# A change to a kernel

A Trainium2 kernel in Tile. Each change is traced through the code before it is run; then its result is given, and at the end why.

## The inputs

From the reference program:

~~~python
D_MODEL = 1024
BATCH = 1
SEQ = 1024
DEPTH = 1
DEC_BATCH = 8
DEC_SEQ = 4
PAST_LEN = 4096
PAGE_SIZE = 128
GROUP_WIDTH = D_MODEL // 2
MIX_WIDTH = 4 * GROUP_WIDTH
CONV_W = 4
GDN_HEADS = 4
GDN_DK = GROUP_WIDTH // GDN_HEADS
GDN_DV = GDN_DK
GDN_CHUNK = 64
SSD_HEADS = 8
SSD_P = GROUP_WIDTH // SSD_HEADS
SSD_GROUPS = 2
SSD_N = 64
SSD_CHUNK = 64
FOX_HEADS = 8
FOX_DH = GROUP_WIDTH // FOX_HEADS
FOX_BLOCK = 128
MEM_LEN = 256
MEM_HEADS = 4
MEM_DH = GROUP_WIDTH // MEM_HEADS
GDN_QKV = 3 * GROUP_WIDTH
SSD_XBC = GROUP_WIDTH + 2 * SSD_GROUPS * SSD_N
FOX_QKV = 3 * GROUP_WIDTH
IN_SPLITS = (GDN_QKV, GDN_HEADS, GDN_HEADS, GROUP_WIDTH,
             SSD_XBC, SSD_HEADS, GROUP_WIDTH,
             FOX_QKV, FOX_HEADS, GROUP_WIDTH,
             GROUP_WIDTH, GROUP_WIDTH)
N_IN = sum(IN_SPLITS)
DEEPNORM_ALPHA = (2 * DEPTH) ** 0.25
DEEPNORM_BETA = (8 * DEPTH) ** -0.25
EPS = 1e-6
NEG_BIG = -1e30
kernel_name = "hymba_gdn_ssd_fox_memory_deepnorm_step"
~~~

The reference program's inputs, by name, type and shape:

~~~text
x_prompt: float32 [1, 1024, 1024]
x_sample: float32 [8, 4, 1024]
state_gdn_conv: float32 [1, 8, 3, 1536]
state_gdn: float32 [1, 8, 4, 128, 128]
state_ssd_conv: float32 [1, 8, 3, 768]
state_ssd: float32 [1, 8, 8, 64, 64]
cache_fox_k: float32 [1, 320, 128, 8, 64]
cache_fox_v: float32 [1, 320, 128, 8, 64]
cache_fox_logf: float32 [1, 320, 128, 8]
cache_mem_k: float32 [1, 8, 256, 4, 128]
cache_mem_v: float32 [1, 8, 256, 4, 128]
page_table: int32 [8, 32]
mem_prompt: float32 [1, 256, 1024]
w_in: float32 [1, 1024, 6424]
gdn_conv_w: float32 [1, 4, 1536]
gdn_conv_b: float32 [1, 1536]
gdn_a_log: float32 [1, 4]
gdn_dt_bias: float32 [1, 4]
gdn_norm_w: float32 [1, 128]
ssd_conv_w: float32 [1, 4, 768]
ssd_conv_b: float32 [1, 768]
ssd_a_log: float32 [1, 8]
ssd_dt_bias: float32 [1, 8]
ssd_d: float32 [1, 8]
ssd_norm_w: float32 [1, 512]
fox_f_bias: float32 [1, 8]
w_mem_kv: float32 [1, 1024, 1024]
w_out: float32 [1, 2048, 1024]
ln_g: float32 [1, 1024]
ln_b: float32 [1, 1024]
~~~

## The kernel

This version passes the check below. Parts that the changes do not touch are left out, as marked.

~~~python
from contextlib import ExitStack, nullcontext
import numpy as np
import concourse.bacc as bacc
import concourse.bass as bass
import concourse.tile as tile
from concourse import mybir
from concourse.bass_utils import run_bass_kernel_spmd
F32 = mybir.dt.float32
F32R = mybir.dt.float32r
BF16 = mybir.dt.bfloat16
I32 = mybir.dt.int32
U32 = mybir.dt.uint32
# ... lines 13 to 15 left out
PSUM = bass.MemoryType.PSUM
DRAM = bass.MemoryType.DRAM
T = 1024
# ... lines 19 to 21 left out
KD = 8
JW = 352
# ... lines 24 to 34 left out
NM, NF = 2, 2
KC = 2
NA, NW = 2, 2
KO = (8, 0)
MARK = (0, 0, 1, 1, 2, 2, 3, 3, 4, 4)
_C = {}
def _const_packs():
# ... lines 42 to 51 left out
    sb = p // 4 == f // 4
# ... lines 53 to 107 left out
def run(gen):
    for _ in gen:
        pass
# ... lines 111 to 133 left out
def _bc(ap, n):
    s = list(ap.shape)
    return ap.unsqueeze(len(s)).to_broadcast(s + [n])
class K:
    def __init__(self, tc, I, O, ctx):
        self.tc, self.nc, self.I, self.O, self.ctx = tc, tc.nc, I, O, ctx
# ... lines 140 to 145 left out
    def c(self, name, rows=128):
        pk, a, b = _C[name]
        return self.C[pk][:rows, a:b]
    def load_const(self, pk, pool, eng=None):
# ... lines 150 to 152 left out
    def pool(self, name, bufs=1, space=None, ctx=None, side=None):
        kw = {"reuse_waits": "tile"} if space is None else {"space": space}
        if side:
            kw["side"] = side
        return (ctx or self.ctx).enter_context(self.tc.tile_pool(name=name, bufs=bufs, **kw))
    def g(self, name):
        pool, tag, bufs = self.bank[_TAG[name]]
        return pool.tile([128, 512], F32, tag=tag, name=name, bufs=bufs)
    def psum(self, name, ctx, side=None, **tags):
        kw = {"side": side} if side else {}
        pool = ctx.enter_context(self.tc.tile_pool(name=name, bufs=1, space=PSUM, reuse_waits="tile", **kw))
        for t, n in tags.items():
            self.bank[t] = (pool, t, n)
    def copy(self, out, in_, eng=None):
        if eng is None:
            eng = "sv"[self.n_evac % 2]
            self.n_evac += 1
        if eng == "s":
            self.nc.scalar.copy(out, in_)
        else:
            self.nc.vector.tensor_copy(out, in_)
    def tr(self, out, in_, n=128):
        self.nc.tensor.transpose(out, in_, self.c("ident", n)[:, :n])
    def setup(self):
        nc, I = self.nc, self.I
        cp = self.cp = self.pool("const")
        dr = self.dr = self.pool("dram", space=DRAM)
        self.bank = {}
# ... lines 181 to 184 left out
        self.pv = cp.tile([128, 95], F32, name="pv")
# ... lines 186 to 203 left out
        self.mixD = [d(f"mixD{g}", 128, 4, T) for g in range(4)]
# ... lines 205 to 208 left out
        nc, I = self.nc, self.I
# ... lines 210 to 217 left out
    def start(self, mem):
# ... lines 219 to 221 left out
        W, rows, P = [], [], [[self.g(f"i{3 * t + j}")[:, :JW] for j in range(3)] for t in range(2)]
# ... lines 223 to 225 left out
        for k in range(KD):
            r = self.row_tile("xr")[:, :TT]
            if k == 0:
                w0 = self.I["w_in"][_TILES["cq0"]]
                wr = self.row_tile("mrow")[:, :KD * 128].rearrange("p (k c) -> p k c", k=KD)
                W.append([self.mx.tile([128, KD, 128], F32R, tag="m" + p, name="m" + p, bufs=NM) for p in "hl"])
# ... lines 232 to 269 left out
        return self.st.tile([128, UW], dtype, tag="row", name=name, bufs=self.nrow)
# ... lines 271 to 281 left out
        (eng or self.se).tensor_tensor(out=l, in0=r, in1=h.bitcast(F32), op=ALU.subtract)
# ... lines 283 to 299 left out
    def projt(self, name, evac, W=None):
# ... lines 301 to 314 left out
    def small(self):
# ... lines 316 to 326 left out
        bias = self.sv[:, 0:20]
# ... lines 328 to 358 left out
        mr = w.tile([128, 20], F32, tag="mr", name="mr", bufs=1)
# ... lines 360 to 366 left out
        gam = self.gam = cp.tile([128, 9, 20], F32, name="gam")
# ... lines 368 to 370 left out
        E = w.tile([128, 8, 8], F32, tag="E", name="E", bufs=1)
# ... lines 372 to 378 left out
        p2 = self.g("cs2")
# ... lines 380 to 415 left out
    def row(self, c, out, eng=None):
        return (eng or self.nc.sync).dma_start(out, self.gS[8 * c:8 * c + 8, :].rearrange("n t -> (n t)").unsqueeze(0).to_broadcast([128, T]))
    def fox_qk(self, which, hp, W=None, done=None):
# ... lines 419 to 460 left out
    def fox(self, hp, ended):
# ... lines 462 to 465 left out
        for h2 in range(2):
            hd = 2 * hp + h2
            a = slice(64 * h2, 64 * h2 + 64)
            q1, k1, k2 = (fx.tile([128, T], F32R, tag=n, name=n, bufs=2) for n in ("q1", "k1", "k2"))
# ... lines 470 to 482 left out
            for m in range(4):
                pair = (2 * m, 2 * m + 1)
                mns, Ss = {}, {}
                for qt in pair:
# ... lines 487 to 489 left out
                    for i, (c0, c1) in enumerate(ch):
                        p = self.g("fs")
                        S = Ss[qt, i] = fx.tile([128, 512], F32, tag="S", name="S", bufs=4)
                        w = c1 - c0
                        w2 = max(w, 256)
                        last = c1 == n
# ... lines 496 to 499 left out
                        nc.vector.tensor_tensor_reduce(out=S[:, :w], in0=p[:, :w], in1=cB[:, c0:c1], op0=ALU.add, op1=ALU.min,
                                                       scale=1.0, scalar=3e38, accum_out=mn[:, i:i + 1])
# ... lines 502 to 509 left out
                for i in range(len(ch)):
                    nb = {qt: min(4, qt + 1 - 4 * i) for qt in pair}
# ... lines 512 to 544 left out
            rr = fx.tile([128, 512], F32, tag="S", name="rr", bufs=4)
# ... lines 546 to 553 left out
    def decode(self):
        nc, I, dp = self.nc, self.I, self.dp
# ... lines 556 to 572 left out
        for gr in range(2):
            ix = dp.tile([128, 32], I32, tag="ix", name="ix", bufs=2)
            nc.scalar.dma_start(ix, I["pt"][4 * gr:4 * gr + 4, :].unsqueeze(1).to_broadcast([4, 32, 32]))
            nc.vector.tensor_scalar(out=ix, in0=ix, scalar1=8.0, scalar2=self.c("hcol"), op0=ALU.mult, op1=ALU.add)
            st = [None, None, None, dp.tile([128, 512], F32, name=f"Oacc{gr}")]
            for j in range(32):
# ... lines 579 to 581 left out
                cb = dp.tile([128, 128], F32, tag="cb", name="cb", bufs=3)
                nc.vector.tensor_tensor_scan(out=cb, data0=lf, data1=self.zcol.to_broadcast([128, 128]),
                                             initial=0.0 if j == 0 else st[2], op0=ALU.add, op1=ALU.add)
                st[2] = cb[:, 127:128]
                kv = [self.page(gr * 4 + b, j) for b in range(4)]
                self.decode_block(QD, gr, st, cb, 128, lambda hp, b: kv[b][:, hp * 128:(hp + 1) * 128], lambda b: kv[b][:, 512:1024])
                yield
            last = dp.tile([128, 1], F32, name=f"last{gr}")
            nc.vector.tensor_copy(last, st[2])
            cb = dp.tile([128, NS], F32, name=f"cnew{gr}")
            nc.vector.scalar_tensor_tensor(out=cb, in0=cn, scalar=last, in1=self.c(f"dnew{gr}"), op0=ALU.add, op1=ALU.add)
            state.append((st, cb))
        for gr in range(2):
            st, cb = state[gr]
            self.decode_block(QD, gr, st, cb, NS, lambda hp, b: self.ks[:, hp, :], lambda b: self.vs)
# ... lines 597 to 600 left out
            nc.vector.scalar_tensor_tensor(out=w.rearrange("p (h d) -> p h d", d=64), in0=w.rearrange("p (h d) -> p h d", d=64),
                                           scalar=r1, in1=_bc(self.c("dmask"), 64), op0=ALU.mult, op1=ALU.mult)
# ... lines 603 to 606 left out
            self.tr(p[:, 0:128], o2.rearrange("p a d -> p (a d)"))
            pv = p[:, 0:128].rearrange("p (b h t) -> p h b t", b=4, h=8)
            for hp in range(4):
                for h2 in range(2):
                    r = slice(64 * h2, 64 * h2 + 64)
                    c = slice(16 * gr, 16 * gr + 16)
                    nc.vector.tensor_tensor(out=self.ms[r, 8 + hp, c].rearrange("p (b t) -> p b t", t=4), in0=pv[r, 2 * hp + h2],
                                            in1=self.gs[r, 8 + hp, c].rearrange("p (b t) -> p b t", t=4), op=ALU.mult)
            yield
    def decode_block(self, QD, gr, st, cb, n, key, value):
# ... lines 617 to 623 left out
        S = dp.tile([128, 128], F32, tag="dS", name="dS", bufs=3)
        mb = dp.tile([128, 4], F32, tag="dmb", name="dmb", bufs=6)
        nc.vector.tensor_tensor_reduce(out=S[:, 0:n], in0=ps[:, 0:n], in1=cb, op0=ALU.add, op1=ALU.min, scale=1.0, scalar=3e38,
                                       accum_out=mb[:, 0:1])
        if m is not None:
            nc.vector.tensor_tensor(out=mb[:, 0:1], in0=mb[:, 0:1], in1=m, op=ALU.min)
            nc.scalar.activation(out=mb[:, 1:2], in_=m, func=AF.Exp, scale=-1.0, bias=mb[:, 0:1])
        nc.scalar.activation(out=S[:, 0:n], in_=S[:, 0:n], func=AF.Exp, scale=-1.0, bias=mb[:, 0:1], accum_out=mb[:, 2:3])
# ... lines 632 to 635 left out
        self.tr(pt[:n, 0:128], S[:, 0:n])
        P = dp.tile([128, 128], F32, tag="dP", name="dP", bufs=3)
        nc.scalar.copy(P[:n], pt[:n, 0:128])
# ... lines 639 to 646 left out
    def page(self, b, j):
        nc = self.nc
        t = self.dp.tile([128, 1024], F32, tag="pg", name="pg", bufs=self.npg)
        after = self.tc.issue_after(self.pages[-4].ins) if len(self.pages) >= 4 else nullcontext()
# ... lines 651 to 654 left out
    def mem(self):
# ... lines 656 to 659 left out
        for a in range(2):
# ... lines 661 to 663 left out
            nc.scalar.copy(h[:, k, :], r)
            nc.vector.tensor_tensor(out=l[:, k, :], in0=r, in1=h[:, k, :].bitcast(F32), op=ALU.subtract)
        W = [self.load_w(self.I["w_mem"][0], mem=True)]
        yield
        for i in range(8):
            if i < 7:
                W.append(self.load_w(self.I["w_mem"][i + 1], mem=True))
            t = mx.tile([128, 256], F32, tag="mt", name="mt", bufs=2)
            yield from self.proj_g(None, lambda j, o, ps: self.copy(t, ps), xh=h, xl=l, width=256, jw=256,
                                   W=W[i])
# ... lines 674 to 676 left out
            else:
                nc.scalar.dma_start(O["mvT"][:, i - 4, :], t)
                p = self.g("mv")
                for m in range(2):
                    self.tr(p[:, m * 128:(m + 1) * 128], t[:, m * 128:(m + 1) * 128])
                t = mx.tile([128, 256], F32, tag="mt", name="mvt", bufs=2)
                self.copy(t, p[:, 0:256])
# ... lines 684 to 695 left out
    def cross(self, h):
# ... lines 697 to 707 left out
        for a in range(2):
            PT = dm.tile([128, 2, 512], F32, tag="PT", name="PT", bufs=2)
            for b2 in range(2):
# ... lines 711 to 716 left out
                P = dm.tile([128, 512], F32, tag="P", name="P", bufs=2)
                for b in range(2):
                    n = 4 * a + 2 * b2 + b
                    s = slice(b * 256, (b + 1) * 256)
                    nc.scalar.activation(out=P[:, s], in_=p[:, s], func=AF.Exp, scale=-1.0, bias=mn[:, b:b + 1], accum_out=rs[:, n:n + 1])
                pT = self.g("cT")
                for m in range(2):
                    for b in range(2):
                        self.tr(pT[:, (2 * m + b) * 128:(2 * m + b + 1) * 128], P[:, b * 256 + m * 128:b * 256 + (m + 1) * 128])
                self.copy(PT[:, :, b2 * 256:(b2 + 1) * 256], pT.rearrange("p (m c) -> p m c", m=2))
# ... lines 727 to 734 left out
        for a in range(2):
            p = self.g("cr")
            for b in range(4):
                n = 4 * a + b
                self.tr(p[:, b * 128:(b + 1) * 128], rs[:, n:n + 1].to_broadcast([128, 128]))
            s = slice(512 * a, 512 * a + 512)
            nc.vector.tensor_tensor(out=g2[:, s], in0=p, in1=g2[:, s], op=ALU.mult)
        nc.scalar.dma_start(self.mixD[3][:, h, :], g2)
    def bexpand(self, pool, src, name, tag, eng, bufs=1):
# ... lines 744 to 746 left out
        for b in range(8):
            eng.tensor_copy(t[:, b, :, 4 * b:4 * b + 4], src[:, :, 4 * b:4 * b + 4])
        return t
    def cross_sample(self):
        nc, dm, I = self.nc, self.dm, self.I
# ... lines 752 to 761 left out
        P = dm.tile([128, 512], F32, tag="P", name="xP", bufs=2)
        nc.vector.tensor_reduce(out=mn, in_=ps[:, 0:256], axis=AX.X, op=ALU.min)
        nc.scalar.activation(out=P[:, 0:256], in_=ps[:, 0:256], func=AF.Exp, scale=-1.0, bias=mn, accum_out=rs)
# ... lines 765 to 767 left out
        for m in range(2):
            self.tr(pT[:, m * 128:(m + 1) * 128], P[:, m * 128:(m + 1) * 128])
# ... lines 770 to 780 left out
        on = dm.tile([128, 128], F32, name="xon")
        nc.vector.tensor_scalar(out=on, in0=o[:, 0:128], scalar1=rs, scalar2=None, op0=ALU.mult)
        p = self.g("zot")
        self.tr(p[:, 0:128], on)
        nc.vector.tensor_tensor(out=self.ms[:, 12:16, :], in0=p[:, 0:128].rearrange("p (h i) -> p h i", h=4), in1=self.gs[:, 12:16, :], op=ALU.mult)
    def conv(self, name, ct, sample, done):
# ... lines 787 to 791 left out
        def ev(j, o, ps):
            m = min(JW, T - o)
            self.copy(u[:, 3 + o:3 + o + m], ps[:, :m], "s")
            if m < JW:
                self.copy(us[:, :, 3:7], ps[:, m:].rearrange("p (b t) -> p b t", t=4), "s")
# ... lines 797 to 801 left out
        nc.scalar.activation(out=y, in_=u[:, 0:CWD], func=AF.Identity, scale=w[:, 0:1], bias=w[:, 4:5])
# ... lines 803 to 812 left out
    def gdn_chunks(self, h, q, k, v):
# ... lines 814 to 820 left out
                nc.tensor.matmul(p[:, c:c + 1], lhsT=j[:, b * 128:(b + 1) * 128], rhs=self.c("one"), start=True, stop=True)
        nc.vector.tensor_copy(self.ssq[:, h, :], p[:, 0:8])
        for n2 in range(4):
# ... lines 824 to 827 left out
            gB, E, ET = two("ggB"), two("gE"), two("gET")
            nc.scalar.dma_start(gB, self.gS[8 * h + 2 * n2:8 * h + 2 * n2 + 2, :].unsqueeze(0).to_broadcast([128, 2, 128]))
            nc.vector.tensor_tensor(out=E, in0=gB, in1=_bc(self.gam[:, c2, h], 128), op=ALU.subtract)
            nc.vector.tensor_scalar(out=ET, in0=E, scalar1=0.0, scalar2=None, op0=ALU.min)
            nc.vector.tensor_scalar(out=E, in0=E, scalar1=0.0, scalar2=None, op0=ALU.max)
            nc.scalar.activation(out=E, in_=E, func=AF.Exp, scale=-1.0)
            nc.scalar.activation(out=ET, in_=ET, func=AF.Exp)
            nc.gpsimd.tensor_tensor(out=E, in0=E, in1=self.c("mstrict").unsqueeze(1).to_broadcast([128, 2, 128]), op=ALU.mult)
            nc.gpsimd.tensor_tensor(out=ET, in0=ET, in1=self.c("mincl").unsqueeze(1).to_broadcast([128, 2, 128]), op=ALU.mult)
            nc.scalar.activation(out=gB, in_=gB, func=AF.Exp)
# ... lines 838 to 840 left out
            for b in range(2):
                s = slice((2 * n2 + b) * 128, (2 * n2 + b + 1) * 128)
                self.tr(p[:, b * 128:(b + 1) * 128], k[:, s])
                self.tr(p[:, 256 + b * 128:256 + (b + 1) * 128], v[:, s])
# ... lines 845 to 857 left out
            nc.vector.tensor_tensor(out=Kp, in0=kv[:, 0], in1=_bc(sc[:, 4, :], 128), op=ALU.mult)
            nc.vector.tensor_tensor(out=Kt, in0=kv[:, 0], in1=_bc(etl, 128), op=ALU.mult)
            for b in range(2):
                nc.scalar.activation(out=Vp[:, b, :], in_=kv[:, 1, b, :], func=AF.Copy, scale=sc[:, 2, b:b + 1])
# ... lines 862 to 864 left out
            for b in range(2):
                s = slice((2 * n2 + b) * 128, (2 * n2 + b + 1) * 128)
                for i, t in enumerate((q, k)):
                    nc.tensor.matmul(p[:, i * 256 + b * 128:i * 256 + (b + 1) * 128], lhsT=k[:, s], rhs=t[:, s], start=True, stop=True)
            for b in range(2):
                nc.vector.scalar_tensor_tensor(out=E[:, b, :], in0=p[:, 256 + b * 128:256 + (b + 1) * 128], scalar=sc[:, 3, b:b + 1],
                                               in1=E[:, b, :], op0=ALU.mult, op1=ALU.mult)
            nc.vector.tensor_tensor(out=ET, in0=p[:, 0:256].rearrange("p (b i) -> p b i", b=2), in1=ET, op=ALU.mult)
            nc.scalar.dma_start(D["A"][:, c2, :], E)
            nc.scalar.dma_start(D["QK"][:, c2, :], ET)
            yield
        L, X, W = (st.tile([64, 16, 16], F32, tag=f"g{n}", name=f"g{n}", bufs=1) for n in "LXW")
# ... lines 877 to 880 left out
        for i in range(1, 16):
            nc.vector.tensor_tensor(out=W[:, 0:i, 0:i], in0=L[:, i:i + 1, 0:i].to_broadcast([64, i, i]),
                                    in1=X[:, 0:i, 0:i].rearrange("p j k -> p k j"), op=ALU.mult)
            nc.vector.tensor_reduce(out=X[:, i, 0:i], in_=W[:, 0:i, 0:i], axis=AX.X, op=ALU.add, negate=True)
        nc.scalar.dma_start(self.dX[h], X)
        yield
    def gdn(self):
        nc, w = self.nc, {}
# ... lines 889 to 895 stand in the diff
        for i in range(8):
            nxt = {}
            solve = self.gdn_solve(i + 1, nxt) if i < 7 else iter(())
            for n, _ in enumerate(self.gdn_scan(i, w)):
                next(solve, None), next(solve, None)
                if n == 1 and i < 7:
                    self.gdn_loads(i + 1)
                yield
            run(solve)
# ... lines 905 to 919 left out
    def big(self, name, src=None, eng=None):
        t = self.ga.tile([128, 4, 128], F32, tag=name, name=name, bufs=NBIG.get(name, 1))
        if src is not None:
            (eng or self.nc.sync).dma_start(t, src)
        return t
    def gdn_solve(self, i, w):
# ... lines 926 to 928 left out
        eng = nc.gpsimd if i == 0 else nc.sync
# ... lines 930 to 935 left out
        A, DT = big("A", D["A"], eng), big("DT")
# ... lines 937 to 940 left out
        for q in Q:
            nc.vector.tensor_tensor(out=AL[q], in0=A[q, :, q], in1=self.c("low")[q].unsqueeze(1).to_broadcast([32, N, 32]), op=ALU.mult)
        p = self.g("lp")
        for n in range(N):
            for i, q in enumerate(Q):
                nc.tensor.matmul(p[q, n * 16:(n + 1) * 16], lhsT=AL[q, n, :], rhs=DT1[q, n, 16:32], start=True, stop=True, tile_position=(32 * i, 32 * i))
        nc.scalar.copy(fl(P1), p[:, 0:N * 16])
        yield
        p = self.g("lt")
        for n in range(N):
            for i, q in enumerate(Q):
                nc.tensor.matmul(p[q, n * 16:(n + 1) * 16], lhsT=D0[q, n, :], rhs=P1[q, n, :], start=True, stop=True, tile_position=(32 * i, 32 * i))
        nc.vector.tensor_tensor(out=DT1[:, :, 16:32], in0=DT1[:, :, 16:32], in1=p[:, 0:N * 16].rearrange("p (n c) -> p n c", n=N), op=ALU.subtract)
# ... lines 954 to 966 left out
        for i in (0, 2):
            nc.scalar.copy(fl(P3[Q[i]]), p[Q[i], 0:N * 32])
# ... lines 969 to 982 left out
        nc.scalar.copy(fl(P2), p[0:64, 0:N * 64])
# ... lines 984 to 989 left out
        Vp, Kp = big("Vp", D["Vp"], eng), big("Kp", D["Kp"], eng)
        w["wv"], w["wk"] = big("wv"), big("wkT")
        for name, e in (("wv", "v"), ("wk", "s")):
# ... lines 993 to 996 left out
            self.copy(fl(w[name]), p, e)
            yield
    def gdn_scan(self, i, w):
# ... lines 1000 to 1004 left out
            self.S = ga.tile([128, 128], F32, tag="S", name="S", bufs=2)
        S, wv, wkT = self.S, w["wv"], w["wk"]
        g2 = g2.rearrange("p n c -> p (n c)")
        so = ga.tile([128, N], F32, tag="so", name="so", bufs=2)
        for n in range(N):
# ... lines 1010 to 1014 left out
            else:
                nc.tensor.matmul(p[:, 0:128], lhsT=wkT[:, n, :], rhs=S, start=True, stop=True)
                nc.vector.tensor_tensor(out=u, in0=wv[:, n, :], in1=p[:, 0:128], op=ALU.subtract)
            po = p[:, 256:384]
            with self.tc.issue_after(nc.tensor.matmul(p[:, 128:256], lhsT=Kt[:, n, :], rhs=u, start=True, stop=True).ins):
# ... lines 1020 to 1033 left out
        nc.vector.tensor_tensor(out=wv, in0=wv, in1=_bc(r, 128), op=ALU.mult)
        p = self.g("sot")
        for n in range(N):
            self.tr(p[:, n * 128:(n + 1) * 128], wv[:, n, :])
        nc.vector.scalar_tensor_tensor(out=g2, in0=p, scalar=self.cw[:, 90:91], in1=g2, op0=ALU.mult, op1=ALU.mult)
        nc.scalar.dma_start(self.mixD[0][:, h, 512 * a:512 * a + 512], g2)
# ... lines 1040 to 1047 left out
    def gdn_sample(self):
# ... lines 1049 to 1053 left out
        for i, s in enumerate((self.beta, self.eg, self.etl, self.gam)):
# ... lines 1055 to 1058 left out
        nc.vector.tensor_tensor(out=t4, in0=p[:, 0:16].rearrange("p (a b) -> p a b", b=4),
                                in1=self.c("hmask").unsqueeze(1).to_broadcast([128, 4, 4]), op=ALU.mult)
# ... lines 1061 to 1063 left out
        for i, s in enumerate((qT, kT, vT)):
            self.tr(p[:, i * 128:(i + 1) * 128], s)
# ... lines 1066 to 1081 left out
        self.tr(p[:, 0:128], rw[:, 3:4].to_broadcast([128, 128]))
        E, ET, qd = sq("xE"), sq("xET"), sq("xqd")
        nc.vector.tensor_scalar(out=E, in0=p[:, 0:128], scalar1=rw[:, 3:4], scalar2=0.0, op0=ALU.subtract, op1=ALU.max)
        nc.vector.tensor_scalar(out=ET, in0=p[:, 0:128], scalar1=rw[:, 3:4], scalar2=0.0, op0=ALU.subtract, op1=ALU.min)
        nc.scalar.activation(out=E, in_=E, func=AF.Exp, scale=-1.0)
        nc.scalar.activation(out=ET, in_=ET, func=AF.Exp)
        nc.scalar.activation(out=j, in_=p[:, 0:128], func=AF.Exp)
        nc.vector.tensor_tensor(out=E, in0=E, in1=self.c("smstrict"), op=ALU.mult)
# ... lines 1090 to 1095 left out
        nc.vector.scalar_tensor_tensor(out=A, in0=p[:, 0:128], scalar=sc[:, 3:4], in1=E, op0=ALU.mult, op1=ALU.mult)
        nc.vector.tensor_tensor(out=QK, in0=p[:, 128:256], in1=ET, op=ALU.mult)
        p = self.g("xat")
        self.tr(p[:, 0:128], A)
        AT, IA, XT = sq("xAT"), sq("xIA"), sq("xXT")
        nc.vector.tensor_copy(AT, p[:, 0:128])
        nc.vector.tensor_tensor(out=IA, in0=self.c("ident"), in1=p[:, 0:128], op=ALU.subtract)
        p = self.g("xa2")
        nc.tensor.matmul(p[:, 0:128], lhsT=AT, rhs=A, start=True, stop=True)
        nc.vector.tensor_tensor(out=AT, in0=self.c("ident"), in1=p[:, 0:128], op=ALU.add)
# ... lines 1106 to 1129 left out
        nc.vector.tensor_tensor(out=u, in0=wv, in1=p[:, 0:128], op=ALU.subtract)
# ... lines 1131 to 1134 left out
        nc.vector.tensor_tensor(out=uM, in0=u.unsqueeze(1).to_broadcast([128, 8, 128]), in1=_bc(self.c("bmask"), 128), op=ALU.mult)
        for h in range(4):
            nc.gpsimd.tensor_tensor(out=St[h], in0=St[h], in1=_bc(self.cdS[:, :, h], 128), op=ALU.mult)
        for h2 in (0, 2):
            for a in range(2):
                P = [self.g("xsu") for _ in range(2)]
# ... lines 1141 to 1152 left out
        on = sq("xon")
        nc.vector.tensor_scalar(out=on, in0=o, scalar1=r, scalar2=None, op0=ALU.mult)
        p = self.g("xot")
        self.tr(p[:, 0:128], on)
        nc.vector.scalar_tensor_tensor(out=self.ms[:, 0:4, :], in0=p[:, 0:128].rearrange("p (h i) -> p h i", h=4), scalar=self.cw[:, 90:91],
                                       in1=self.gs[:, 0:4, :], op0=ALU.mult, op1=ALU.mult)
    def ssd_finish(self, y, gate, rows):
        nc, sb = self.nc, self.sb2
        nc.vector.tensor_tensor(out=y, in0=y, in1=gate, op=ALU.mult)
        j = sb.tile([128, 512], BF16, tag="bj", name="bj", bufs=1)
        so = sb.tile([128, 1], F32, tag="bso", name="bso", bufs=2)
        nc.scalar.activation(out=j[:rows], in_=y, func=AF.Square, accum_out=so[:rows])
        r = sb.tile([128, 1], F32, tag="br", name="br", bufs=2)
        nc.vector.tensor_scalar(out=so[:rows], in0=so[:rows], scalar1=1.0 / 512, scalar2=4 * EPS, op0=ALU.mult, op1=ALU.add)
        nc.gpsimd.tensor_tensor(out=r[:rows], in0=so[:rows], in1=self.c("mhalf", rows)[:, 0:1], op=ALU.pow)
        nc.vector.tensor_scalar(out=y, in0=y, scalar1=r[:rows], scalar2=None, op0=ALU.mult)
    def ssd(self):
        nc, sb = self.nc, self.sb2
        h = sb.tile([128, 4, 64], F32, name="hst")
        nc.gpsimd.memset(h, 0.0)
        cd = sb.tile([128, 8, 4], F32, name="hcd")
# ... lines 1174 to 1182 stand in the diff
            s = slice(n * 128, (n + 1) * 128)
            E = sb.tile([128, 8, 128], F32, tag="bE", name="bE", bufs=2)
            nc.sync.dma_start(E, gam8[n, 4:12, :].unsqueeze(0).to_broadcast([128, 8, 128]))
            bx = sb.tile([128, 6, 128], F32, tag="bx", name="bx", bufs=2)
# ... lines 1187 to 1195 stand in the diff
            xdt = sb.tile([128, 8, 64], F32, tag="xdt", name="xdt", bufs=2)
            xtl = sb.tile([128, 8, 64], F32, tag="xtl", name="xtl", bufs=1)
            nc.vector.tensor_tensor(out=xdt, in0=v3(p), in1=_bc(self.dt[:, n, :], 64), op=ALU.mult)
# ... lines 1199 to 1219 stand in the diff
            Y = [self.g("by") for _ in range(2)]
            for k in range(4):
                for g in range(2):
                    q, c = 64 * (k % 2), 128 * (k // 2)
                    nc.tensor.matmul(Y[g][q:q + 64, c:c + 128], lhsT=xdt[:, 4 * g + k, :], rhs=E[:, 4 * g + k, :],
                                     start=(k < 2), stop=(n == 0 and k > 1), tile_position=(0, q))
            if n:
                for k in range(4):
                    for g in range(2):
                        q, c = 64 * (k % 2), 128 * (k // 2)
                        nc.tensor.matmul(Y[g][q:q + 64, c:c + 128], lhsT=h[G[g], k, :], rhs=Cg[G[g], k, :],
                                         start=False, stop=(k > 1), tile_position=(64 * g, q))
            y = sb.tile([128, 4, 128], F32, tag="by", name="by", bufs=2)
            for i in range(4):
                nc.vector.scalar_tensor_tensor(out=y[:, i, :], in0=bx[:, i, :], scalar=self.Dc[:, i:i + 1],
                                               in1=Y[i // 2][:, 128 * (i % 2):128 * (i % 2) + 128], op0=ALU.mult, op1=ALU.add)
            ph = self.g("bh")
            for g in range(2):
                nc.tensor.matmul(ph[G[g], 0:256], lhsT=bt[:, G[g]], rhs=xtl[:, 4 * g:4 * g + 4, :], start=True, stop=True, tile_position=(0, 64 * g))
            if n:
                nc.gpsimd.tensor_tensor(out=h, in0=h, in1=_bc(cd[:, n, :], 64), op=ALU.mult)
            nc.vector.tensor_tensor(out=h, in0=h, in1=ph[:, 0:256].rearrange("p (h c) -> p h c", h=4), op=ALU.add)
            nc.vector.tensor_tensor(out=y, in0=y, in1=gt, op=ALU.mult)
            j = sb.tile([128, 4, 128], F32, tag="bj", name="bj", bufs=1)
            nc.scalar.activation(out=j, in_=y, func=AF.Square)
            j2 = sb.tile([128, 128], F32, tag="bj2", name="bj2", bufs=1)
            nc.vector.tensor_reduce(out=j2, in_=j.rearrange("p i t -> p t i"), axis=AX.X, op=ALU.add)
            p = self.g("bq")
            nc.tensor.matmul(p[:, 0:1], lhsT=j2, rhs=self.c("one"), start=True, stop=True)
# ... lines 1249 to 1255 stand in the diff
    def ssd_sample(self):
        nc, sb = self.nc, self.sb2
        v3 = lambda t: t.rearrange("p (h c) -> p h c", h=8)
        xs = self.bs
        p = self.g("yt")
        for i in range(4):
            self.tr(p[:NS, i * 128:(i + 1) * 128], xs[:, i, :])
        R = slice(0, NS)
        xdt, xD, xtl = (sb.tile([128, 8, 64], F32, tag=t, name="s" + t, bufs=2 if t != "xtl" else 1) for t in ("xdt", "xD", "xtl"))
        nc.vector.tensor_tensor(out=xdt[R], in0=v3(p[:NS]), in1=_bc(self.dt[:NS, 8, :], 64), op=ALU.mult)
        nc.vector.tensor_tensor(out=xD[R], in0=v3(p[:NS]), in1=_bc(self.sv[:NS, 32:40], 64), op=ALU.mult)
        nc.vector.tensor_tensor(out=xtl[R], in0=xdt[R], in1=_bc(self.etl[:NS, 8, 4:12], 64), op=ALU.mult)
        cz = sb.tile([128, 2, NS], F32, name="scz")
        nc.vector.memset(cz, 0.0)
        for g in range(2):
            r = slice(64 * g, 64 * g + 64)
            nc.vector.tensor_copy(cz[r, g, :], xs[r, 5, :])
        CM = sb.tile([128, 8, 2, NS], F32, name="sCM")
# ... lines 1274 to 1279 left out
        self.tr(p[:NS, 0:128], xs[:, 4, :])
        nc.tensor.matmul(p[:NS, 128:192], lhsT=xs[:, 4, :], rhs=cz.rearrange("p g i -> p (g i)"), start=True, stop=True)
        BM = sb.tile([NS, 8, 128], F32, name="sBM")
        nc.vector.tensor_tensor(out=BM, in0=p[:NS, 0:128].unsqueeze(1).to_broadcast([NS, 8, 128]), in1=_bc(self.c("bmask", NS), 128), op=ALU.mult)
        cb = sb.tile([NS, 2, NS], F32, name="scb")
        nc.vector.tensor_tensor(out=cb, in0=p[:NS, 128:192].rearrange("p (g i) -> p g i", g=2),
                                in1=self.c("smincl", NS)[:, 0:NS].unsqueeze(1).to_broadcast([NS, 2, NS]), op=ALU.mult)
        p = self.g("yge")
        for hh in range(8):
            self.tr(p[:NS, hh * NS:(hh + 1) * NS], self.gam[:NS, 8, 4 + hh:5 + hh].to_broadcast([NS, NS]), NS)
        E = sb.tile([NS, 8, NS], F32, name="sE")
        nc.vector.tensor_tensor(out=E, in0=p[:NS, 0:256].rearrange("p (h i) -> p h i", h=8), in1=_bc(self.gam[:NS, 8, 4:12], NS), op=ALU.subtract)
        nc.vector.tensor_scalar(out=E, in0=E, scalar1=0.0, scalar2=None, op0=ALU.min)
        nc.scalar.activation(out=E, in_=E, func=AF.Exp)
        for g in range(2):
            nc.vector.tensor_tensor(out=E[:, 4 * g:4 * g + 4, :], in0=E[:, 4 * g:4 * g + 4, :], in1=cb[:, g:g + 1, :].to_broadcast([NS, 4, NS]), op=ALU.mult)
        py = self.g("yy")
        for hh in range(8):
            nc.tensor.matmul(py[:NS, hh * 64:(hh + 1) * 64], lhsT=E[:, hh, :], rhs=xdt[R, hh, :], start=True, stop=True)
        y = sb.tile([128, 8, 64], F32, tag="by", name="sy", bufs=2)
        nc.vector.tensor_tensor(out=y[R], in0=v3(py[:NS]), in1=xD[R], op=ALU.add)
        cd = sb.tile([128, 8, 4], F32, name="scd")
        for g in range(2):
            r = slice(64 * g, 64 * g + 64)
# ... lines 1304 to 1310 stand in the diff
                                 start=(b2 == 0 and b == 0), stop=(b2 == 3 and b == 1))
            pu = self.g("yu")
            for b in range(2):
                for g in range(2):
                    nc.tensor.matmul(pu[64 * g:64 * g + 64, b * 256:(b + 1) * 256], lhsT=BM[:, 2 * b2 + b, 64 * g:64 * g + 64],
                                     rhs=xtl[R, 4 * g:4 * g + 4, :].rearrange("p h c -> p (h c)"), start=True, stop=True, tile_position=(0, 64 * g))
            hv = hs.rearrange("p b (h c) -> p b h c", h=4)
            for b in range(2):
                nc.vector.tensor_tensor(out=hv[:, b], in0=hv[:, b], in1=_bc(cd[:, 2 * b2 + b, :], 64), op=ALU.mult)
            hf = hs.rearrange("p b c -> p (b c)")
            nc.vector.tensor_tensor(out=hf, in0=hf, in1=pu, op=ALU.add)
            nc.scalar.dma_start(self.O["sss"][:, 2 * b2:2 * b2 + 2, :], hs)
        t = sb.tile([128, 8, 64], F32, tag="xD", name="syt", bufs=2)
        for g in range(2):
            q = slice(4 * g, 4 * g + 4)
            nc.vector.tensor_tensor(out=t[R, q, :], in0=pi[NS * g:NS * g + NS, 0:256].rearrange("p (h c) -> p h c", h=4), in1=_bc(self.eg[:NS, 8, 4 + 4 * g:8 + 4 * g], 64), op=ALU.mult)
        nc.vector.tensor_tensor(out=y[R], in0=y[R], in1=t[R], op=ALU.add)
        yf = y[R].rearrange("p h c -> p (h c)")
        p = self.g("ygs")
        for i in range(4):
            self.tr(p[:NS, i * 128:(i + 1) * 128], self.gs[:, 4 + i, :])
        self.ssd_finish(yf, p[:NS], NS)
        p = self.g("yo")
# ... lines 1334 to 1349 stand in the diff
        nc = self.nc
        if first:
            self.accs = self.ow.tile([128, 1024], F32, name="accs")
        for a in range(2):
            s = slice(512 * a, 512 * a + 512)
            p = self.g("op")
            for k in range(4):
                q = 32 * k
                nc.tensor.matmul(p[q:q + 32, :], lhsT=self.ms[:, k0 + k, :], rhs=W[k][1][:, s], start=True, stop=True, tile_position=(0, q))
            if first:
                nc.scalar.copy(self.accs[:, s], p)
            else:
                nc.vector.tensor_tensor(out=self.accs[:, s], in0=self.accs[:, s], in1=p, op=ALU.add)
    def residual(self, n):
# ... lines 1364 to 1371 stand in the diff
    def out(self, k0, k1, W, first=False, last=False, pre=()):
        nc, I, O, op = self.nc, self.I, self.O, self.op
        g, kn, q0 = k0 // 4, k1 - k0, k0 % 4
        if last:
            lg, lb = (self.op2.tile([128, 1024], F32, name=n) for n in ("lg", "lb"))
            nc.scalar.dma_start(lg, I["lng"].to_broadcast([128, 1024]))
# ... lines 1378 to 1384 stand in the diff
                mh, ml = pre.pop(0) if pre else self.mixed(k0, k1, n)
            if first and n >= NA:
                self.residual(n)
            if last:
                st = op.tile([128, 2, 6], F32, tag="st", name="st", bufs=2)
            for a in range(2):
                s = slice(512 * a, 512 * a + 512)
                p = self.g("op")
                if n < 8:
                    for k in range(kn):
                        for q, (l, w) in enumerate(((mh, 0), (mh, 1), (ml, 0))):
                            nc.tensor.matmul(p[:m], lhsT=l[:, k, :], rhs=W[k][0][:, w, s], start=(k == 0 and q == 0), stop=(k == kn - 1 and q == 2))
# ... lines 1397 to 1402 left out
                if last:
                    nc.vector.bn_stats(out=st[:m, a, :], in_=acc[:, s])
            if last:
# ... lines 1406 to 1412 left out
                if n == 7:
                    for s in S:
                        nc.vector.scalar_tensor_tensor(out=acc[:, s], in0=acc[:, s], scalar=mv[:, 0:1], in1=lg[:, s], op0=ALU.subtract, op1=ALU.mult)
# ... lines 1416 to 1418 left out
                else:
                    nc.vector.scalar_tensor_tensor(out=r[:m, 0:1], in0=mv[:m, 0:1], scalar=-1.0, in1=r[:m, 1:2], op0=ALU.mult, op1=ALU.mult)
                    for s in S:
                        nc.scalar.activation(out=acc[:, s], in_=acc[:, s], func=AF.Identity, scale=r[:m, 1:2], bias=r[:m, 0:1])
# ... lines 1423 to 1426 left out
    def projections(self):
# ... lines 1428 to 1432 left out
        for h in range(4):
            rows = []
            for i, n in enumerate(("aq", "ak", "av")):
# ... lines 1436 to 1442 left out
    def projections_b(self, i0, i1):
        for i in range(i0, i1):
            if self.marks and i > i0:
                self.behind = self.marks[MARK[i - i0]]
            if i < 6:
                yield from self.conv(f"bx{i}", 12 + i, self.bs[:, i, :], lambda t: self.nc.scalar.dma_start(self.bD[i], t))
# ... lines 1449 to 1453 left out
    def run(self):
        nc = self.nc
        self.nrow, self.npg, self.nwo, self.nwr, self.nwh = 7, 10, 4, 1, 2
        R = lambda name, cx: self.pool(name, ctx=cx, side="right")
        cr, cl = ExitStack(), ExitStack()
        with ExitStack() as self.ctx_x:
# ... lines 1460 to 1463 left out
            with ExitStack() as cw, ExitStack() as cp1:
                self.wp = self.pool("w", ctx=cw)
                self.st = self.pool("stage", ctx=cw)
                self.psum("pst", cw, pt=2)
                self.psum("psd", cp1, "right", dA=1, dT=1, dO=2)
                with ExitStack() as cx:
# ... lines 1470 to 1480 left out
                    run(mem)
                with ExitStack() as cd:
                    self.dp = R("dec", cd)
                    self.pt = self.dp.tile([1, 256], I32, name="pt")
                    nc.scalar.dma_start(self.pt, self.I["pt"].rearrange("b j -> (b j)").unsqueeze(0))
# ... lines 1486 to 1492 left out
                    run(proj)
            self.wp = self.pool("w2", ctx=self.ctx_x)
            self.st = self.pool("stage2", ctx=self.ctx_x)
# ... lines 1496 to 1506 left out
            nc.vector.tensor_copy(self.identb, self.c("ident"))
            def foxes():
# ... lines 1509 to 1511 left out
                run(ended)
            fox, gdn = foxes(), self.gdn()
            next(gdn)
            weave((fox, 64), (gdn, 37))
            run(fox), run(gdn)
            run(self.projections_b(NB, 10))
# ... lines 1518 to 1523 stand in the diff
                    run(self.cross(h))
            W = self.out_w(12, 16)
            pre = [self.mixed(12, 16, n) for n in range(2)]
            cr.close()
            self.psum("psr", cl, "right", op=3, s1=3)
            self.op = R("outp", cl)
# ... lines 1530 to 1535 stand in the diff
                    self.dm = self.pool("crsm", ctx=cy)
                    self.cross_sample()
                with ExitStack() as cy:
                    self.ga = self.pool("gdns", ctx=cy)
                    self.load_const("A", self.ga, nc.sync)
                    self.gdn_sample()
                with ExitStack() as cy:
                    self.sb2, sb2 = self.pool("ssds", ctx=cy), self.sb2
# ... lines 1544 to 1560 stand in the diff
    "sgs": (128, 4, 8, 128), "sss": (128, 8, 256),
}
def _layout(inp):
    f = lambda n: np.asarray(inp[n])
    w_in = f("w_in")[0]
    a = {}
# ... lines 1567 to 1593 left out
def kernel(**inputs):
    arrays = _layout(inputs)
    nc = bacc.Bacc("TRN2", target_bir_lowering=False, num_devices=1)
    I = {k: nc.dram_tensor("in_" + k, v.shape, mybir.dt.from_np(v.dtype), kind="ExternalInput").ap() for k, v in arrays.items()}
    O = {k: nc.dram_tensor("out_" + k, s, F32, kind="ExternalOutput").ap() for k, s in _OUTS.items()}
    with tile.TileContext(nc, schedule_with_timeline_sim=True) as tc, ExitStack() as ctx:
        K(tc, I, O, ctx).run()
# ... lines 1601 to 1608 left out
    return tuple(np.ascontiguousarray(t) for t in (
# ... lines 1610 to 1618 left out
~~~

## The check

Each version is built for the chip and then run in the instruction-level simulator with its race detector on. The run must end, and the outputs must be finite and agree with the reference within bounds. A version can fail by a data race, a semaphore race, a deadlock, NaN or inf, wrong values, a read of memory that it has not written, or a refusal by the build. The simulator fills memory that was never written with NaN and refuses most reads of bytes that still belong to an earlier tile. Tile gives a tile its slot at its first write; tiles of one tag take their slots in the order in which the code first writes them, while other ready work may be reordered; a deadlock over slots is found when the kernel is built. The race detector takes semaphore waits and drains, with what follows from them, as order. Queue order serves between TensorE's matmuls and transposes, except in the row-tile case below; on another engine it does not order a compute instruction's write after an earlier compute instruction's read, whatever the distance. It also counts as data races, when nothing orders them, two engines on one PSUM bank and 32-partition quadrant, reads included; two matmuls from different row tiles of one tiling mode into one bank and quadrant; and two Pool instructions in which different Q7 cores both read or both write the same 16 partitions, the cores being counted from each operand's start partition. A wait on an engine's compute instruction covers its earlier compute instructions. Most reads of SBUF or PSUM bytes last written under another tensor's name are refused, padding included.

## Change 1, to the kernel above

~~~diff
--- before.py
+++ after.py
@@ -889,7 +889,7 @@
         self.scan = self.g("su")
         self.D1z = [self.ga.tile([128, 4, 32], F32, name=f"D1z{i}") for i in range(2)]
         for t in self.D1z:
-            nc.vector.memset(t, 0.0)
+            nc.gpsimd.memset(t, 0.0)
         self.gdn_inv(0)
         run(self.gdn_solve(0, w))
         self.gdn_loads(0)
@@ -1174,9 +1174,6 @@
         G = [slice(64 * g, 64 * g + 64) for g in range(2)]
         for g in range(2):
             nc.gpsimd.tensor_copy(cd[G[g]], self.cdP[G[g], :, 4 + 4 * g:8 + 4 * g])
-        Cz = [sb.tile([128, 2, 128], F32, name=f"Cz{i}") for i in range(2)]
-        for c in Cz:
-            nc.gpsimd.memset(c, 0.0)
         gam8 = self.gS.rearrange("(c n) t -> n c t", n=8)
         v3 = lambda t: t.rearrange("p (h c) -> p h c", h=8)
         for n in range(8):
@@ -1187,9 +1184,6 @@
             nc.sync.dma_start(bx, self.bD[:, :, s].rearrange("i p t -> p i t"))
             gt = sb.tile([128, 4, 128], F32, tag="bgl", name="bgl", bufs=2)
             nc.sync.dma_start(gt, self.gbD[:, :, s].rearrange("i p t -> p i t"))
-            cz = Cz[n % 2]
-            for g in range(2):
-                nc.gpsimd.tensor_copy(cz[G[g], g, :], bx[G[g], 5, :])
             p = self.g("bt")
             for i in range(4):
                 self.tr(p[:, i * 128:(i + 1) * 128], bx[:, i, :])
@@ -1199,21 +1193,22 @@
             nc.gpsimd.tensor_tensor(out=xtl, in0=xdt, in1=_bc(self.etl[:, n, 4:12], 64), op=ALU.mult)
             p = self.g("bb")
             self.tr(p[:, 0:128], bx[:, 4, :])
-            nc.tensor.matmul(p[:, 128:384], lhsT=bx[:, 4, :], rhs=cz, start=True, stop=True)
+            p2 = self.g("bb")
+            for g, o in enumerate((p[:, 128:256], p2[:, 0:128])):
+                nc.tensor.matmul(o, lhsT=bx[G[g], 4, :], rhs=bx[G[g], 5, :], start=True, stop=True)
             bt = sb.tile([128, 128], F32, tag="bt", name="bt", bufs=2)
             nc.scalar.copy(bt, p[:, 0:128])
             cb = sb.tile([128, 2, 128], F32, tag="cb", name="cb", bufs=2)
-            nc.vector.tensor_tensor(out=cb, in0=p[:, 128:384].rearrange("p (g i) -> p g i", g=2),
-                                    in1=self.c("mincl").unsqueeze(1).to_broadcast([128, 2, 128]), op=ALU.mult)
+            for g, o in enumerate((p[:, 128:256], p2[:, 0:128])):
+                nc.vector.tensor_tensor(out=cb[:, g, :], in0=o, in1=self.c("mincl"), op=ALU.mult)
             if n:
                 Cg = sb.tile([128, 4, 128], F32, tag="Cg", name="Cg", bufs=1)
                 for g in range(2):
                     nc.scalar.activation(out=Cg[G[g]], in_=E[G[g], 4 * g:4 * g + 4, :], func=AF.Exp)
                 nc.gpsimd.tensor_tensor(out=Cg, in0=Cg, in1=bx[:, 5:6, :].to_broadcast([128, 4, 128]), op=ALU.mult)
             for hh in range(8):
-                nc.vector.tensor_scalar(out=E[:, hh, :], in0=E[:, hh, :], scalar1=self.gam[:, n, 4 + hh:5 + hh], scalar2=0.0,
-                                        op0=ALU.subtract, op1=ALU.min)
-            nc.scalar.activation(out=E, in_=E, func=AF.Exp)
+                nc.scalar.activation(out=E[:, hh, :], in_=E[:, hh, :], func=AF.Relu, scale=-1.0, bias=self.gam[:, n, 4 + hh:5 + hh])
+            nc.scalar.activation(out=E, in_=E, func=AF.Exp, scale=-1.0)
             for g in range(2):
                 nc.gpsimd.tensor_tensor(out=E[:, 4 * g:4 * g + 4, :], in0=E[:, 4 * g:4 * g + 4, :],
                                         in1=cb[:, g:g + 1, :].to_broadcast([128, 4, 128]), op=ALU.mult)
@@ -1249,7 +1244,6 @@
             r = sb.tile([128, 1], F32, tag="bso", name="bso", bufs=2)
             nc.vector.tensor_scalar(out=r, in0=p[:, 0:1], scalar1=1.0 / 512, scalar2=4 * EPS, op0=ALU.mult, op1=ALU.add)
             nc.gpsimd.tensor_tensor(out=self.rsB[:, n:n + 1], in0=r, in1=self.c("mhalf")[:, 0:1], op=ALU.pow)
-            nc.vector.tensor_tensor(out=y, in0=y, in1=_bc(self.pv[:, 91:95], 128), op=ALU.mult)
             nc.scalar.dma_start(self.mixD[1][:, :, s], y)
             yield
         nc.scalar.dma_start(self.O["pss"].rearrange("g s h c -> (g s) h c"), h)
@@ -1304,7 +1298,7 @@
             nc.vector.tensor_copy(cd[r], self.cdS[r, :, 4 + 4 * g:8 + 4 * g])
         pi = self.g("yi")
         for b2 in range(4):
-            hs = sb.tile([128, 2, 256], F32, tag="shs", name="shs", bufs=2)
+            hs = sb.tile([128, 2, 256], F32, tag="shs", name="shs", bufs=4)
             nc.sync.dma_start(hs, self.I["sst"][:, 2 * b2:2 * b2 + 2, :])
             for b in range(2):
                 nc.tensor.matmul(pi[:2 * NS, 0:256], lhsT=CM[:, 2 * b2 + b].rearrange("p g i -> p (g i)"), rhs=hs[:, b, :],
@@ -1334,16 +1328,21 @@
         for i in range(4):
             self.tr(p[:, i * NS:(i + 1) * NS], yf[:, i * 128:(i + 1) * 128], NS)
         nc.vector.tensor_tensor(out=self.ms[:, 4:8, :], in0=p[:, 0:128].rearrange("p (e i) -> p e i", e=4), in1=_bc(self.pv[:, 91:95], NS), op=ALU.mult)
-    def out_w(self, k0, k1):
+    def out_w(self, k0, k1, pool=None):
         nc, ow = self.nc, self.ow
         W = []
         for k in range(k0, k1):
-            w = ow.tile([128, 2, 1024], F32R, tag="wo", name="wo", bufs=self.nwo)
+            w = (pool or ow).tile([128, 2, 1024], F32R, tag="wo", name="wo", bufs=self.nwo)
             r = ow.tile([128, 1024], F32, tag="wq", name="wq", bufs=4)
             with self.tc.issue_after(self.res[min(NW, len(self.res)) - 1].ins) if self.res else nullcontext():
                 nc.sync.dma_start(r, self.I["w_out"][k])
-            nc.scalar.copy(w[:, 0, :], r)
-            nc.vector.tensor_tensor(out=w[:, 1, :], in0=r, in1=w[:, 0, :].bitcast(F32), op=ALU.subtract)
+            if k0 == 4:
+                f = self.pv[:, 87 + k:88 + k]
+                nc.scalar.activation(out=w[:, 0, :], in_=r, func=AF.Identity, scale=f)
+                nc.vector.scalar_tensor_tensor(out=w[:, 1, :], in0=r, scalar=f, in1=w[:, 0, :].bitcast(F32), op0=ALU.mult, op1=ALU.subtract)
+            else:
+                nc.scalar.copy(w[:, 0, :], r)
+                nc.vector.tensor_tensor(out=w[:, 1, :], in0=r, in1=w[:, 0, :].bitcast(F32), op=ALU.subtract)
             W.append((w, r))
         return W
     def out_s(self, k0, W, first=False):
@@ -1364,8 +1363,9 @@
         self.res.append(self.nc.sync.dma_start(self.acc[:, n, :], self.I["x"][n * 128:(n + 1) * 128, :]))
     def mixed(self, k0, k1, n):
         nc, kn, q0 = self.nc, k1 - k0, k0 % 4
-        raw, mh, ml = (self.ow.tile([128, kn, 128], d, tag=t, name=t, bufs=2) for t, d in (("mr", F32), ("mh", F32R), ("ml", F32R)))
-        nc.sync.dma_start(raw, self.mixD[k0 // 4][:, q0:q0 + kn, n * 128:(n + 1) * 128])
+        pool, nb, eng = self.mixp
+        raw, mh, ml = (pool.tile([128, kn, 128], d, tag=t, name=t, bufs=nb) for t, d in (("mr", F32), ("mh", F32R), ("ml", F32R)))
+        eng.dma_start(raw, self.mixD[k0 // 4][:, q0:q0 + kn, n * 128:(n + 1) * 128])
         nc.scalar.copy(mh, raw)
         nc.gpsimd.tensor_tensor(out=ml, in0=raw, in1=mh.bitcast(F32), op=ALU.subtract)
         return mh, ml
@@ -1378,7 +1378,7 @@
             nc.scalar.dma_start(lb, I["lnb"].to_broadcast([128, 1024]))
             xs = self.op2.tile([NS, 1024], F32, name="xs")
             nc.scalar.dma_start(xs, I["x"][T:TT, :])
-        for n in ((8,) if last else ()) + tuple(range(8)):
+        for n in (0, 8, 1, 2, 3, 4, 5, 6, 7) if last else range(8):
             m = 128 if n < 8 else NS
             acc = self.acc[:, n, :] if n < 8 else xs
             if n < 8:
@@ -1518,6 +1518,7 @@
         with cl:
             self.psum("pss", cl, s2=2)
             self.ow = self.pool("outw", ctx=cl)
+            self.mixp = self.ow, 2, nc.sync
             with ExitStack() as cc:
                 self.dm = self.pool("crs", ctx=cc)
                 for h in range(4):
@@ -1530,6 +1531,7 @@
             self.acc = self.op.tile([128, 8, 1024], F32, name="acc")
             for n in range(NA):
                 self.residual(n)
+            self.mixp = self.op, 3, nc.gpsimd
             with ExitStack() as cx:
                 self.sb2 = R("ssd", cx)
                 with ExitStack() as cy:
@@ -1544,17 +1546,20 @@
                     self.load_const("A", self.sb2, nc.sync)
                     self.ssd_sample()
                     self.sb2 = sb2
+                ow2 = self.pool("outw2", ctx=cl)
                 run(self.ssd())
                 self.out_s(12, W, first=True)
+                V = self.out_w(KO[0], KO[0] + 4, ow2)
                 run(self.out(12, 16, W, first=True, pre=pre))
-                for k in KO:
-                    W = self.out_w(k, k + 4)
-                    self.out_s(k, W)
-                    run(self.out(k, k + 4, W))
+                self.out_s(KO[0], V)
+                W = self.out_w(KO[1], KO[1] + 4)
+                run(self.out(KO[0], KO[0] + 4, V))
+                self.out_s(KO[1], W)
+                V = self.out_w(4, 8, ow2)
+                run(self.out(KO[1], KO[1] + 4, W))
             self.op2 = self.pool("outl", ctx=cl)
-            W = self.out_w(4, 8)
-            self.out_s(4, W)
-            run(self.out(4, 8, W, last=True))
+            self.out_s(4, V)
+            run(self.out(4, 8, V, last=True))
 _OUTS = {
     "yp": (1024, 1024), "ys": (32, 1024), "pco": (128, 18, 3), "sco": (128, 18, 8, 3), "pgs": (128, 4, 128), "pss": (2, 64, 4, 64),
     "kT": (128, 4, TT), "vT": (128, 4, TT), "logf": (128, 9, 8), "mkT": (128, 4, 256), "mvT": (128, 4, 256),
~~~

### Trace

1. Hunks in order.
- a. `D1z` memset moves from VectorE to GpSimd.
- b. `Cz` tiles, their memset and the `cz` copies are removed from `ssd`.
- c. One K=128 matmul becomes two K=64 matmuls into `p[:, 128:256]` and a new PSUM tile `p2`, both named "bb"; `cb` is written per group.
- d. The VectorE subtract/min on `E` becomes ScalarE Relu, then Exp with `scale=-1.0`.
- e. The multiply of `y` by `pv[:, 91:95]` leaves `ssd`.
- f. Tag "shs" goes from 2 to 4 slots.
- g. `out_w` takes a pool for "wo"; for `k0 == 4` it scales by `pv[:, 87+k]`.
- h. `mixed` takes pool, slot count and DMA engine from `self.mixp`.
- i. The last `out` walks n as 0, 8, 1..7.
- j. `mixp` is set to (`ow`, 2, sync), later (`op`, 3, gpsimd).
- k. New pool `ow2` on `cl`; `out_w` calls are hoisted, alternating `V` and `W`.

2. Hunk a. `D1z` is SBUF, so GpSimd may write it. All 128 partitions start at partition 0, so each Q7 core writes its own 16. Tile tracks the write for later readers on any engine.

3. Hunks b, c: values. Before, `cz[G[g], g, :]` held C rows of group g and zeros elsewhere. Column block g of the product was therefore the sum over partitions 64g..64g+63 of `bx[:,4]` times `bx[:,5]`. The new matmul g contracts exactly those partitions, `lhsT=bx[G[g], 4, :]`, `rhs=bx[G[g], 5, :]`, giving [128,128]. Both operands start at partition 64g, matching one row position. `cb[:, g, :]` is [128,128] against `mincl` [128,128], with one PSUM input. The waits lost are those on `cz`; TensorE now waits directly on the `bx` DMA, which it already read for the transpose.

4. Hunk c: banks. Do the two row tiles share a bank? The Trainium skill, "PSUM — Partial Sum Buffer", states that different row tiles must not access one bank at the same time. g=0 (rows 0..63) writes `p`; g=1 (rows 64..127) writes `p2`, a second live tile from `p2 = self.g("bb")`, hence another bank. The transpose into `p[:, 0:128]` is a full 128-row instruction, a different tiling mode, and queue order serves between it and g=0. `start=True` on g=0 clears bits only; the transposed data in columns 0:128 stays for `nc.scalar.copy(bt, p[:, 0:128])`. ScalarE and VectorE both read `p`, and Tile serialises same-bank pairs of two engines within one tile.

5. Hunk c: slot reuse across row tiles. A slot last written by g=1 may next be written by a row-tile-0 matmul. The new tile's first write waits for the release of `p2`, which depends on the VectorE read into `cb[:, 1, :]`, which itself waited on matmul g=1. That chain of waits orders them.

6. Hunk c: slot count. `_TAG["bb"]` is left out; printed candidates are `s2=2`, `op=3`, `s1=3`. Take the worst, two slots shared by all of ssd's tiles. For n=0: "bt" takes slot 0 and is released after the `xdt` read. `p` takes slot 1, and `p2` takes slot 0 after that release. `p` frees after `bt` and `cb[:,0]`; `p2` frees after `cb[:,1]`. None of those readers needs a further PSUM tile. `Y[0]`, `Y[1]` then take both slots and free after the four `y` ops; "bh" and "bq" follow singly. For n=1..7 the same holds, the extra `h`/`Cg` matmuls needing only SBUF. No cycle forms with two slots or more.

7. Hunk d. Old: exp(min(E − γ, 0)). New: Relu(−E + γ) = max(γ − E, 0), and exp of its negative is exp(min(E − γ, 0)). The bias is an SBUF [128,1] fp32 pointer. The ScalarE neighbour is the `Cg` activation reading raw `E[G[g], 4g:4g+4, :]` for n ≥ 1, traced before the in-place Relu. That is now a same-engine write after read, where queue order does not count. Tile records the dependency from the tile's access history and emits the wait itself; nothing here sits in a critical section. The Trainium skill, "ScalarE: Activation LUTs", lists relu among the fillers in every table set.

8. Hunks e, g: values. `y[p, i, t]` was scaled by `pv[p, 91+i]` after the square-sum, so `rsB` is unchanged. The contraction uses `l[:, k, :]` against `W[k][0]`, channel p of block k. Scaling weight row p by `pv[p, 87+k]`, k=4..7, uses columns 91..94, inside the 95 columns. The high part is r·f rounded to F32R, and the low part is r·f − high. Only the call `out_w(4, 8, ow2)` has `k0 == 4`, since `KO = (8, 0)`.

9. Is the sample path scaled twice? `ssd_sample` still multiplies `ms[:, 4:8, :]` by `pv[:, 91:95]`. `out_s` uses `rhs=W[k][1][:, s]`, and `W.append((w, r))` makes that the raw `r`, never scaled. One factor is applied. The n=8 branch of `out` (lines 1397 to 1402) is left out; `if n < 8:` guards the only printed use of `W[k][0]`.

10. Hunk k: "wq", 4 slots in `ow`. Order: set 12, `out_s(12)`, set 8, `out_s(8)`, set 0, `out_s(0)`, set 4, `out_s(4)`. Each set's loads are traced after the previous set's `out_s`, its last printed reader, so slots free without waiting on anything later. Set 8's copies stand before `out(12,16)` on ScalarE but need only `out_s(12)`.

11. Hunk k: "wo", 4 slots per pool. `ow` holds set 12, then set 0; `ow2` holds set 8, then set 4. Set 0 is traced after `out(12,16)`, and set 4 after `out(8,12)`. Readers precede each reuse. `V` from `ow2` is read after `cx` closes, and `ow2` lives on `cl`. It opens after the "ssds" pool closes, on the left above `ow`, while `cx` holds a right-side pool; `op2` opens above it.

12. Space. `ow2` adds 4 × 8 KiB = 32 KiB per partition. The `mixed` tags in `op` add 3 × 3 × 2 KiB = 18 KiB; "shs" adds 4 KiB; `Cz` returns 2 KiB. Known late residents: `ow` 32 + 16 + 12 = 60, `acc` 32, `accs` 4, and ssd tags near 40. With the additions that is about 190 KiB, plus constants whose sizes are left out, against about 208 usable. The total cannot be formed.

13. Hunks h, j. `pre` tiles come from `ow` with 2 slots and are consumed at n=0, 1; later tiles come from `op` with 3. The GpSimd DMA is F32 to F32 from DRAM. `mixD[1]` is written by `ssd`, traced before `out(4, 8)`. The GpSimd `ml` op waits on its DMA and on `mh`, with all operands starting at partition 0. "shs" with 4 slots covers the 4 trips.

14. Hunk i. n=8 works on `xs` and needs `accs`, complete after `out_s(4, V)`, traced earlier. `st` is allocated per trip. The special case `n == 7` remains last. `pre` is empty on this call.

15. Weighing. No printed line gives a certain fault. The riskiest new access is the pair of row-tiled matmuls, closed by `p2 = self.g("bb")` giving g=1 its own bank. Residual risks, in order: SBUF space with `ow2` (refusal), then the ScalarE write after read on `E`. The forecast is a pass.

Verdict before the run: it passes the check (chance of passing: 66 in 100).

### Result

The version passed the check. It also gave the right result on a Trainium2 chip.

## Why change 1 passed

A near version failed with a data race:

~~~text
PsumBankConflict: PSUM bank conflict (core 0): PE WRITE(bb_16345) and the earlier PE WRITE(bb_16345) both use PSUM bank 4, partitions 0-31, and nothing orders them: the earlier instruction is PE instruction #6921 and engine PE is only synchronized with PE instructions through #6915. PSUM collision: two Tensor Engine matmuls from different row tiles (stationary operands at SBUF partitions 0 and 64, tiling mode 64x128) write the same PSUM bank quadrant (partitions 0-127 and 0-127) without ordering. The PE array runs different row tiles of one tiling mode concurrently; on trn2 this is NRT error 1004 (PSUM_COLLISION) at 4 or more fp32 columns per matmul and silently wrong sums at 1-2 columns.
[cut]
~~~

From that version to this one:

~~~diff
--- before.py
+++ after.py
@@ -1193,14 +1193,13 @@
             nc.gpsimd.tensor_tensor(out=xtl, in0=xdt, in1=_bc(self.etl[:, n, 4:12], 64), op=ALU.mult)
             p = self.g("bb")
-            d = nc.tensor.matmul(p[:, 128:256], lhsT=bx[G[0], 4, :], rhs=bx[G[0], 5, :], start=True, stop=True)
-            with self.tc.issue_after(d.ins):
-                d = nc.tensor.transpose(p[:, 0:128], bx[:, 4, :], self.c("ident"))
-            with self.tc.issue_after(d.ins):
-                nc.tensor.matmul(p[:, 256:384], lhsT=bx[G[1], 4, :], rhs=bx[G[1], 5, :], start=True, stop=True)
+            self.tr(p[:, 0:128], bx[:, 4, :])
+            p2 = self.g("bb")
+            for g, o in enumerate((p[:, 128:256], p2[:, 0:128])):
+                nc.tensor.matmul(o, lhsT=bx[G[g], 4, :], rhs=bx[G[g], 5, :], start=True, stop=True)
             bt = sb.tile([128, 128], F32, tag="bt", name="bt", bufs=2)
             nc.scalar.copy(bt, p[:, 0:128])
             cb = sb.tile([128, 2, 128], F32, tag="cb", name="cb", bufs=2)
-            nc.vector.tensor_tensor(out=cb, in0=p[:, 128:384].rearrange("p (g i) -> p g i", g=2),
-                                    in1=self.c("mincl").unsqueeze(1).to_broadcast([128, 2, 128]), op=ALU.mult)
+            for g, o in enumerate((p[:, 128:256], p2[:, 0:128])):
+                nc.vector.tensor_tensor(out=cb[:, g, :], in0=o, in1=self.c("mincl"), op=ALU.mult)
             if n:
                 Cg = sb.tile([128, 4, 128], F32, tag="Cg", name="Cg", bufs=1)
~~~

The weakest place is the split of one K=128 matmul into two K=64 matmuls in `ssd`. `lhsT=bx[G[0], 4, :]` starts at partition 0 and `lhsT=bx[G[1], 4, :]` at partition 64, so they are different row tiles. The deciding rule stands in the message and in the Trainium skill, "PSUM — Partial Sum Buffer": different row tiles of one tiling mode must not write one bank and quadrant unordered.

`p2 = self.g("bb")` keeps it right. Group 1 writes `p2[:, 0:128]`, a second live tile in another bank, while group 0 writes `p[:, 128:256]`.

The near version wrote `p[:, 128:256]` and `p[:, 256:384]` of one tile. Its message names `bb_16345` twice, bank 4, stationary operands at partitions 0 and 64, tiling mode 64x128: these two matmuls, the earlier being #6921. `tc.issue_after` and the transpose between them gave queue order only, with PE synchronized through #6915. By the message such a collision is error 1004 on trn2; no chip run of that version is shown (not run).

The `tile_position=(64 * g, q)` matmuls in the kernel are protected the same way, `Y[g]` being one tile per row tile. The earlier single matmul with zero-padded `cz` used all 128 rows.

The trace in hindsight. The forecast was right. Step 4 decided it, on `p2 = self.g("bb")`, the line the near version lacked.

Step 12 does add up tiles that are not live together: "shs" is a tag of the "ssds" pool, which closes before `ow2` opens (step 11), so its 4 KiB do not belong in one sum with the 32 KiB of `ow2`, and the estimate is too high by that much.

Steps resting on left-out lines or a guess: step 6 assumed two slots since `_TAG["bb"]` is not printed; step 9 could not see the n=8 branch of `out`; step 12 estimated "ssd tags near 40" and formed no total.

The result settles both residual doubts for this version: the build found space for `ow2` and no slot cycle, and the race detector reported nothing on the ScalarE write after read on `E`. Values also agreed, which covers steps 7 to 9.

To carry over. When a K=128 matmul is split into K=64 matmuls whose operands start at partitions 0 and 64, check that each writes its own PSUM tile or other quadrants, or that a wait or an explicit drain orders them. Disjoint columns of one bank, `issue_after`, or a full-array transpose in between did not order them here.
